# A change to a kernel

A Trainium2 kernel in Tile. Each change is traced through the code before it is run; then its result is given, and at the end why.

## The inputs

From the reference program:

~~~python
D_MODEL = 2048
BATCH = 1
SEQ = 256
DEPTH = 1
GRID_W = 64
CTX_LEN = 256
D_MIX = D_MODEL
HG_WIDTH = D_MIX // 2
HG_HEADS = 8
HG_DK = HG_WIDTH // HG_HEADS
HG_DV = HG_WIDTH // HG_HEADS
HG_CHUNK = 64
RG_WIDTH = D_MIX - HG_WIDTH
RG_BLOCKS = 8
RG_BW = RG_WIDTH // RG_BLOCKS
RG_CONV = 4
RG_C = 8.0
FFN_CONV = 3
D_FF = 11 * D_MODEL // 4
N_PROJ = 5 * HG_WIDTH + 2 * RG_WIDTH
EPS = 1e-6
kernel_name = "hybrid_hgrn2_rglru_dit_trunk"
_first_inputs = setup_inputs
_narrow_inputs = setup_inputs
~~~

The reference program's inputs, by name, type and shape:

~~~text
x: float32 [1, 256, 2048]
c: float32 [1, 2048]
ctx: float32 [1, 256, 2048]
c_ctx: float32 [2048]
w_mod: float32 [1, 2048, 12288]
b_mod: float32 [1, 12288]
norm_g: float32 [1, 4, 2048]
w_in: float32 [1, 2048, 7168]
hg_lower_bounds: float32 [1, 2, 1024]
hg_norm_g: float32 [1, 1024]
rg_conv_w: float32 [1, 4, 1024]
rg_conv_b: float32 [1, 1024]
rg_wa: float32 [1, 2, 8, 128, 128]
rg_ba: float32 [1, 2, 1024]
rg_wx: float32 [1, 2, 8, 128, 128]
rg_bx: float32 [1, 2, 1024]
rg_lambda: float32 [1, 2, 1024]
w_out: float32 [1, 2048, 2048]
ffn_w_up: float32 [1, 2048, 11264]
ffn_conv_w: float32 [1, 3, 11264]
ffn_conv_b: float32 [1, 11264]
ffn_w_down: float32 [1, 5632, 2048]
~~~

## The kernel

This version passes the check below. Parts that the changes do not touch are left out, as marked.

~~~python
from contextlib import ExitStack
import numpy as np
import concourse.bass as bass
import concourse.tile as tile
from concourse import mybir
from concourse._compat import with_exitstack
F32 = mybir.dt.float32
F32R = mybir.dt.float32r
U8 = mybir.dt.uint8
AF = mybir.ActivationFunctionType
OP = mybir.AluOpType
PSUM = bass.MemoryType.PSUM
D = 2048
KC = D // 128
T = 256
NH = 8
DFF = 11 * D // 4
NJ = DFF // 128
GW = 64
GR = T // GW
EPS = 1e-6
_SM = {}
# ... lines 23 to 27 left out
SMALL = _off
EARLY = [("rx", 0), ("rx", 1), ("rx", 2), ("zf", 0), ("zb", 0), ("v", 0)]
ORDER = [("q", 0), ("zf", 1), ("zb", 1), ("rx", 3), ("v", 1), ("q", 1),
# ... lines 31 to 37 left out
BASE = {"q": 0, "zf": 8, "zb": 16, "v": 24, "g": 32, "rx": 40, "rg": 48}
# ... lines 39 to 57 left out
):
# ... lines 59 to 61 left out
    def sub(t, off, dims):
        return bass.AP(tensor=t.tensor, offset=t.offset + off, ap=[list(t.ap[0])] + dims)
    cp = ctx.enter_context(tc.tile_pool(name="cp", bufs=1))
    wp = ctx.enter_context(tc.tile_pool(name="wp", bufs=1))
    mp = ctx.enter_context(tc.tile_pool(name="mp", bufs=2))
    psm = ctx.enter_context(tc.tile_pool(name="psm", bufs=3, space=PSUM))
    psl = ctx.enter_context(tc.tile_pool(name="psl", bufs=2, space=PSUM))
    pss = ctx.enter_context(tc.tile_pool(name="pss", bufs=1, space=PSUM))
    psx = ctx.enter_context(tc.tile_pool(name="psx", bufs=1, space=PSUM))
    def mbank():
        return psm.tile([128, 512], F32, name="mb", tag="mb")
    def lbank():
        return psl.tile([128, 512], F32, name="lv", tag="lv")
    turn = {"s": 0}
    def sbank(which=None):
        if which is None:
            which = turn["s"] = 1 - turn["s"]
        return pss.tile([128, 512], F32, name="sd", tag=f"sd{which}")
    def xbank():
        return psx.tile([128, 512], F32, name="xb", tag="xb")
    sm = cp.tile([128, SMALL], F32, name="sm")
    nc.sync.dma_start(sm, small)
    def P(name, k=0, n=1):
        o = _SM[name] + k
        return sm[:, o:o + n]
    ident = cp.tile([128, 128], F32, name="ident")
    masks = cp.tile([128, 7, 128], U8, name="masks")
    sel = cp.tile([4, 2], F32, name="sel")
    ones = cp.tile([128, 1], F32, name="ones")
    dve.memset(ones, 1.0)
    entries = []
    gens = []
# ... lines 94 to 96 left out
    H = 1024
    LATER = object()
    BACK = ("rg_all", "mod2_all", "mod2_sum", "norms", "mix_gen", "transposes", "gate2", "second_norm", "gate_rows",
            "first_norm")
    RING = 3
    DEPTH = 4
    LEAD = 2
    def add_entry(**e):
        e["half0"] = len(halves)
        e["nh"] = e.get("nh", 2)
        halves.extend((len(entries), h) for h in range(e["nh"]))
        entries.append(e)
    def fetch(upto=None):
        while state["fetch"] < (upto or len(entries)):
            j = state["fetch"]
            if j >= RING:
                e = entries[j - RING]
                if state["next"] <= j - RING if e["nh"] == 0 else state["split"] < e["half0"] + e["nh"]:
                    return
            fetched[j] = wp.tile([128, D], F32, name="wf", tag="wf", bufs=RING)
            n = entries[j]["nh"] * H or D
            nc.sync.dma_start(fetched[j][:, :n], entries[j]["src"])
            state["fetch"] += 1
    def split_to(k, lo=dve):
        while state["split"] <= min(k, len(halves) - 1):
            j, h = halves[state["split"]]
            if j not in fetched or (entries[state["next"]]["nh"] == 0 and j > state["next"] + 1):
                return
            wh = wp.tile([128, H], F32R, name="wh", tag="wh", bufs=DEPTH)
            wl = wp.tile([128, H], F32R, name="wl", tag="wl", bufs=DEPTH)
            w = fetched[j][:, h * H:(h + 1) * H]
            if entries[j].get("hi") == "dve":
                dve.tensor_copy(wh, w)
            else:
                act.activation(wh, w, AF.Copy)
            lo.tensor_tensor(wl, w, wh.bitcast(F32), op=OP.subtract)
            ring[state["split"]] = (wh, wl)
            state["split"] += 1
            fetch()
    def step(which=None):
        later = []
        for g in which or list(gens):
# ... lines 139 to 148 left out
    def alive(*names):
        return [g for g in gens if g.__name__ in names]
    def drain():
        while gens:
            step()
# ... lines 154 to 170 left out
    def run_group(n):
        i = state["next"]
        ps = [entries[i + b]["view"]() for b in range(n)]
        for kc in range(KC):
            for b in range(n):
                k = entries[i + b]["half0"]
                entries[i + b]["mmk"](ps[b], kc, lambda h: ring[k + h], kc)
        for b in range(n):
            entries[i + b]["done"]()
        state["next"] += n
    def tasks_after(gen):
        gens.insert(sum(g.__name__ not in BACK for g in gens), gen)
    def add_s1(src, h, n, after, view=None, hi="act", order=range(KC)):
        box = {}
        nt = n // 128
        per = KC // nt
        def start():
            box["ps"] = mbank()[:, :n] if view is None else view()
            return box["ps"]
        def mmk(ps, kc, get, i):
            wh, wl = get(kc // 8)
            w = slice(kc % 8 * 128, (kc % 8 + 1) * 128)
            hh, hl = h["hh"][:, kc, :n], h["hl"][:, kc, :n]
            pe.matmul(ps, wh[:, w], hh, start=(i == 0), stop=False)
            pe.matmul(ps, wh[:, w], hl, start=False, stop=False)
            pe.matmul(ps, wl[:, w], hh, start=False, stop=(i == KC - 1))
        def mm(c, get):
            if c == 0:
                start()
            for i in range(c * per, (c + 1) * per):
                mmk(box["ps"], order[i], get, i)
        def done():
            g = after(box["ps"])
            if g is not None:
                tasks_after(g)
        add_entry(src=src, nt=nt, mm=mm, mmk=mmk, view=start, done=done, hi=hi)
    pre = ExitStack()
    hp = tc.tile_pool(name="hp", bufs=1, side="right")
    hpool = hp.__enter__()
    h1 = {"hh": hpool.tile([128, KC, 512], F32R, name="hh"), "hl": hpool.tile([128, KC, 512], F32R, name="hl")}
    lp_ = tc.tile_pool(name="oyp", bufs=1)
    oyp = lp_.__enter__()
    oy = oyp.tile([128, KC, T], F32, name="oy")
    ot, yt = oy[:, :NH, :], oy[:, NH:, :]
    tp = pre.enter_context(tc.tile_pool(name="tp", bufs=1))
    xt = [oy.rearrange("p (k a) t -> p k (a t)", a=2), tp.tile([128, KC // 2, 512], F32, name="xt")]
    def xk(kc, n=1):
        h, k = divmod(kc, KC // 2)
        return xt[h][:, k:k + n, :] if n > 1 else xt[h][:, k, :]
    mod1 = {}
    def add_mod1(g, q, after, whole):
        rows = 2 if whole else 4
        def mm(c, get):
# ... lines 224 to 226 left out
            for k in range(4):
# ... lines 228 to 234 left out
                pe.matmul(ps, cc, wh[:, s], start=(q == 0 and k == 0), stop=False)
                pe.matmul(ps, cc, wl[:, s], start=False, stop=(q == 3 and k == 3))
        def done():
            if q == 3:
                tasks_after(after(mod1["ps"], sel if rows == 4 else ident[0:2, 0:2]))
        add_entry(src=wmod[g, q], nt=1, nh=0 if whole else 2, mm=mm, done=done)
    s1 = cp.tile([128, 2, KC], F32, name="s1")
    sh1 = cp.tile([128, 2, KC], F32, name="sh1")
    def mod1_sums(ps, sel):
        n = sel.shape[0]
        sb = tp.tile([4, 512], F32, name="msb", tag="msb", bufs=2)[0:n, :]
        act.activation(sb, ps[0:n, :], AF.Copy)
        yield
        if n == 4:
            yield
        for j in range(4):
            pe.matmul(ps[:, 2 * j:2 * j + 2], sb[:, j * 128:(j + 1) * 128], sel, start=True, stop=True)
        yield
        return ps[:, 0:8].rearrange("p (j w) -> p w j", w=2)
    def mod1_shift(g):
        def gen(ps, sel):
            v = yield from mod1_sums(ps, sel)
            b = P("bm", 4 * g, 4)[:, None, :].to_broadcast([128, 2, 4])
            dve.tensor_tensor(sh1[:, :, 4 * g:4 * g + 4], v, b, op=OP.add)
        return gen
    def mod1_scale(g):
        def h1_gen(ps, sel):
            v = yield from mod1_sums(ps, sel)
            b = P("bm", 16 + 4 * g, 4)[:, None, :].to_broadcast([128, 2, 4])
            g0 = P("g", 4 * g, 4)[:, None, :].to_broadcast([128, 2, 4])
            d = s1[:, :, 4 * g:4 * g + 4]
            dve.tensor_tensor(d, v, b, op=OP.add)
            dve.scalar_tensor_tensor(d, d, 1.0, g0, op0=OP.add, op1=OP.mult)
            if g:
                yield
            while not xdone:
                yield
            for kc in range(4 * g, 4 * g + 4):
                f = tp.tile([128, 512], F32, name="hf", tag="hf", bufs=2)
                for w in range(2):
                    t = slice(w * 256, (w + 1) * 256)
                    act.activation(h1["hh"][:, kc, t], xk(kc)[:, t], AF.Identity,
                                   bias=sh1[:, w, kc:kc + 1], scale=s1[:, w, kc:kc + 1])
                    (pool if 0 < g < 3 else dve).tensor_scalar(
                        f[:, t], xk(kc)[:, t], s1[:, w, kc:kc + 1], sh1[:, w, kc:kc + 1], op0=OP.mult, op1=OP.add)
                dve.tensor_tensor(h1["hl"][:, kc, :], f, h1["hh"][:, kc, :].bitcast(F32), op=OP.subtract)
# ... lines 281 to 285 left out
    def add_early(g, third):
        def mm(c, get):
            wh, wl = get(0)
            b = 2 * third + c
            if g == 0:
                early[b] = (mbank, mbank, mbank, lbank, lbank, xbank)[b]()
            for k in range(4):
                kc = 4 * g + k
                w = slice(c * 512 + k * 128, c * 512 + (k + 1) * 128)
                pe.matmul(early[b], wh[:, w], h1["hh"][:, kc, :], start=(kc == 0), stop=False)
                pe.matmul(early[b], wh[:, w], h1["hl"][:, kc, :], start=False, stop=False)
                pe.matmul(early[b], wl[:, w], h1["hh"][:, kc, :], start=False, stop=(kc == KC - 1))
        def done():
            if g == 3:
                for b in range(2 * third, 2 * third + 2):
                    name, i = EARLY[b]
                    tasks_after(rx_raw(i, early[b]) if name == "rx" else raw(name, early[b]))
        add_entry(src=wearly[g, third], nt=2, nh=1, mm=mm, done=done, after=("h1_gen",))
    due = iter((15, 17, 19, 23, 25, 27, 29, 31, 32, 32, 32, 32))
    todo = [(g, third) for g in range(4) for third in range(3)]
    n = next(due)
    for i in range(32):
        g, q = divmod(i, 4)
        g, kind = divmod(g, 2)
        add_mod1(4 * kind + g, q, (mod1_shift, mod1_scale)[kind](g), i < 16)
        while todo and n == i + 1:
            add_early(*todo.pop(0))
            n = next(due, None)
    n_start = len(entries)
    afters = {
        "rx": lambda b, ps: rx_raw(b, ps), "rg": lambda b, ps: rgate_gen(b, ps), "zf": lambda h, ps: z_gen(h, 0, ps),
        "zb": lambda h, ps: z_gen(h, 1, ps), "v": lambda h, ps: v_gen(h, ps), "q": lambda h, ps: q_gen(h, ps),
        "g": lambda h, ps: g_gen(h, ps)}
    for i, (name, b) in enumerate(ORDER):
        add_s1(win[i], h1, 512 if name in ("rx", "zf", "zb", "v") else 256,
               lambda ps, name=name, b=b: afters[name](b, ps), hi="dve" if name == "rg" else "act")
    n_close = len(entries) - 2
    n_g = len(entries)
    mix = {}
    last = [0, 1, 2, 3, 4, 5, 8, 9, 10, 11, 12, 13, 14, 15, 6, 7]
    for n in range(KC):
        add_s1(wout[n], mix, 256, lambda ps, n=n: out_gen(n, ps), order=last if n == 0 else range(KC))
    n_out = len(entries)
    h2 = {}
    upbox = {}
    def up_view(j, half):
        def f():
            upbox[j, half] = (mbank, lbank)[half]()[:, :T + 2]
            return upbox[j, half]
        return f
    for j in range(NJ):
        add_s1(wup[j], h2, T + 2, lambda ps: None, view=up_view(j, 0))
        add_s1(wup[NJ + j], h2, T + 2, lambda ps, j=j: up_gen(j), view=up_view(j, 1))
    n_up = len(entries)
    dn = {}
    def down_mm(half, kc, tb, wh, wl, ns=(0, 1)):
        ah, al = dn[half * NJ + kc]
        t = slice(tb * 128, (tb + 1) * 128)
        for a, w, first, last in ((ah, wh, True, False), (ah, wl, False, False), (al, wh, False, True)):
            for n in ns:
                s = slice(n * 512, (n + 1) * 512)
                pe.matmul(dn["ps" + str(half)][tb * 2 + n], a[:, t], w[:, s],
                          start=(kc == 0 and first), stop=(kc == NJ - 1 and last))
    def add_down(half, u):
        def mm(c, get):
            kc = 2 * u + c
            if u == 0 and c == 0:
                dn["ps" + str(half)] = [lbank(), lbank(), sbank(), sbank()] if half == 0 else \
                    [xbank(), mbank(), mbank(), mbank()]
            last = u >= NJ // 2 - 2 and half == 1
            if not last:
                for tb in range(2):
                    down_mm(half, kc, tb, *get(c))
                dn.pop(half * NJ + kc)
            elif u == NJ // 2 - 2:
                dn["w", c] = get(c)
            else:
                for ns in (((0, 1),), ((0,), (1,)))[c]:
                    for k in range(4):
                        down_mm(half, NJ - 4 + k, c, *(dn["w", k] if k < 2 else get(k - 2)), ns)
                    for n in ns:
                        final(c, n)
        def pre(c):
            k = half * NJ + 2 * u + c + 2
            if k < 2 * NJ:
                act_split(k)
        def done():
            if u == NJ // 2 - 1:
                if half == 0:
                    tasks_after(down_gen())
        add_entry(src=wdn[half, u], nt=2, mm=mm, done=done, pre=pre)
    for half in range(2):
        for u in range(NJ // 2):
            add_down(half, u)
    nc.sync.dma_start(sel, sel_d)
    fetch()
    def load_x(q):
        nc.sync.dma_start(xk(4 * q, 4), xs[:, 4 * q:4 * q + 4, :])
    load_x(0)
    nc.sync.dma_start(ident, ident_d)
    mf32 = tp.tile([128, 7 * 128], F32, name="mf32")
    cs = cp.tile([128, 2, KC], F32, name="cs")
    c4 = cp.tile([128, KC, 4], F32R, name="c4")
    sg = tp.tile([128, 32], F32, name="csg")
    act.activation(sg, P("c", 0, 32), AF.Sigmoid)
    dve.tensor_tensor(cs.rearrange("p w k -> p (w k)"), sg, P("c", 0, 32), op=OP.mult)
    cv = cs.rearrange("p w k -> p k w")
    c4v = c4.rearrange("p k (w s) -> p k w s", s=2)
    act.activation(c4v[:, :, :, 0], cv, AF.Copy)
    dve.tensor_tensor(c4v[:, :, :, 1], cv, c4v[:, :, :, 0].bitcast(F32), op=OP.subtract)
    lb = cp.tile([128, 2 * NH], F32, name="lb")
    oml = cp.tile([128, 2 * NH], F32, name="oml")
    sp4, sp8 = P("c", 0, 16), P("c", 16, 16)
    def gate_consts():
        ss_ = tp.tile([128, 16], F32, name="lbs")
        se = tp.tile([128, 16], F32, name="lbe")
        sr = tp.tile([128, 16], F32, name="lbr")
        la = tp.tile([128, 16], F32, name="la")
        lu = tp.tile([128, 16], F32, name="lu")
        lz = tp.tile([128, 16], F32, name="lz")
        lp = tp.tile([128, 16], F32, name="lp")
        lam = P("lam", 0, 16)
        act.activation(la, lam, AF.Abs)
        act.activation(lu, la, AF.Sigmoid, scale=-1.0)
        dve.tensor_tensor(ss_, P("lb", 0, 16), P("lb", 0, 16), op=OP.subtract)
        yield
# ... lines 412 to 423 left out
        for m in (13, 11, 9, 7, 5, 3, 1):
            dve.tensor_tensor(lp, lp, lu, op=OP.mult)
            dve.tensor_scalar(lp, lp, 2.0 / m, None, op0=OP.add)
            if m % 4 == 1:
                yield
        dve.tensor_tensor(lp, lp, lz, op=OP.mult)
        dve.tensor_scalar(la, lam, -1.0, 0.0, op0=OP.mult, op1=OP.max)
        dve.tensor_tensor(lp, lp, la, op=OP.add)
        dve.tensor_scalar(sp4, lp, 4.0, None, op0=OP.mult)
        dve.tensor_scalar(sp8, lp, -8.0, None, op0=OP.mult)
    dummy = cp.tile([128, 1], F32, name="dummy")
    def sqrt_table():
        act.activation(dummy, ones, AF.Sqrt)
    def rsqrt(dst, src, scale, t1, t2):
        dve.tensor_scalar(t1, src, scale, EPS, op0=OP.mult, op1=OP.add)
        act.activation(t2, t1, AF.Sqrt)
        dve.reciprocal(dst, t2)
        dve.tensor_tensor(t2, dst, dst, op=OP.mult)
        dve.scalar_tensor_tensor(t2, t2, -0.5, t1, op0=OP.mult, op1=OP.mult)
        dve.scalar_tensor_tensor(dst, t2, 1.5, dst, op0=OP.add, op1=OP.mult)
    rq = cp.tile([128, 3, 16], F32, name="rq")
    def token_sums(sqs, nb, bank=sbank):
        ps = bank()
        for b in range(nb):
            for i, sq in enumerate(sqs):
                pe.matmul(ps[:, b:b + 1], sq[:, b * 128:(b + 1) * 128], ones,
                          start=(i == 0), stop=(i == len(sqs) - 1))
        return ps[:, :nb]
    def spread(cols, nb, bank=sbank):
        ps = bank()
        for b in range(nb):
            pe.matmul(ps[:, b * 128:(b + 1) * 128], cols[:, b:b + 1].to_broadcast([128, 128]), ident,
                      start=True, stop=True)
        return ps[:, :nb * 128]
    xdone = []
    def first_norm():
        qs = tp.tile([128, 2, 512], F32, name="qs0")
        for q in range(4):
            if q < 3:
                load_x(q + 1)
            for i in range(4 * q, 4 * q + 4, 2):
                sq = tp.tile([128, 2, 512], F32, name="sq", tag="sq", bufs=2)
                act.activation(sq, xk(i, 2), AF.Square)
                if i:
                    dve.tensor_tensor(qs, qs, sq, op=OP.add)
                else:
                    dve.tensor_copy(qs, sq)
            yield
        dve.tensor_tensor(qs[:, 0, :], qs[:, 0, :], qs[:, 1, :], op=OP.add)
        nc.sync.dma_start(mf32, masks_d)
        yield
        yield
        sums = token_sums([qs[:, 0, :]], 4, lbank)
        yield
        c = rq[:, :, 0:4]
        rsqrt(c[:, 0, :], sums, 1.0 / D, c[:, 1, :], c[:, 2, :])
        yield
        pb = spread(c[:, 0, :], 4, lbank)
        yield
        rb0 = tp.tile([128, 512], F32, name="rb0")
        act.activation(rb0, pb, AF.Copy)
        for kc in range(KC):
            pool.tensor_tensor(xk(kc), xk(kc), rb0, op=OP.mult)
        xdone.append(1)
        yield from gate_consts()
    gens.append(first_norm())
    oyf = oy.rearrange("p k t -> p (k t)")
    def raw(name, ps):
        o = {"zf": 0, "zb": 512, "v": 1024}[name]
        act.activation(oyf[:, o:o + 512], ps, AF.Copy)
        raws[name] = oyf[:, o:o + 512]
        return
        yield
    fdone = set()
    def rx_raw(b, ps):
        if b < 7:
            o = {0: 8, 1: 6, 2: 14, 3: 12, 4: 6, 5: 14, 6: 6}[b] * T
            t = oyf[:, o:o + 512]
        else:
            while NH - 1 not in fdone:
                yield
            t = hq.tile([128, 2, 512], F32, name="f", tag="f", bufs=1)[:, 0, :]
        act.activation(raster(t[:, :T]), colmaj(ps[:, :T]), AF.Copy)
        act.activation(t[:, T:], ps[:, T:], AF.Copy)
        rgsrc[b] = t
    def raster(t):
        return t.rearrange("p (r w) -> p w r", r=GR)
    def colmaj(t):
        return t.rearrange("p (w r) -> p w r", r=GR)
    run(n_start)
    while alive("gen", "h1_gen", "raw", "rx_raw"):
        step()
    pool.tensor_copy(masks.rearrange("p l t -> p (l t)"), mf32)
    pre.close()
    gg1 = cp.tile([128, KC], F32, name="gg1")
    s2 = cp.tile([128, KC], F32, name="s2")
    sh2 = cp.tile([128, KC], F32, name="sh2")
    mod2 = {}
    def mod2_fetch(u):
        g, kc = divmod(u, KC)
        if 8 + g < 24 and u not in mod2:
            mod2[u] = mp.tile([128, 512], F32, name="wm", tag="wm", bufs=5)
            nc.sync.dma_start(mod2[u], wmod[8 + g, kc // 4][:, (kc % 4) * 512:(kc % 4 + 1) * 512])
    def mod2_acc(g, acc):
        for kc in range(KC):
            u = KC * g + kc
            for ahead in range(5):
                mod2_fetch(u + ahead)
            w = mod2.pop(u)
            cc = cs[:, 0, kc:kc + 1]
            if kc == 0:
                dve.tensor_scalar(acc, w, cc, None, op0=OP.mult)
            else:
                dve.scalar_tensor_tensor(acc, w, cc, acc, op0=OP.mult, op1=OP.add)
            yield
    def mod2_gen():
        for g in range(12):
            acc = mp.tile([128, 512], F32, name="macc", tag="macc", bufs=2)
            yield from mod2_acc(g, acc)
            gens.append(mod2_sum(g, acc))
    def mod2_sum(g, acc):
        yield
        yield
        yield
        ps = xbank()
        for j in range(4):
            pe.matmul(ps[:, j:j + 1], acc[:, j * 128:(j + 1) * 128], ones, start=True, stop=True)
        v = rq[:, 2, 8 + g % 2 * 4:12 + g % 2 * 4]
        act.activation(v, ps[:, 0:4], AF.Copy)
        yield
        kind, k0 = divmod(g, 4)
        k0 *= 4
        d = (gg1, sh2, s2)[kind][:, k0:k0 + 4]
        dve.tensor_tensor(d, v, P("bm", 32 + 4 * g, 4), op=OP.add)
        if kind == 0:
            dve.tensor_tensor(d, d, P("g", 16 + k0, 4), op=OP.mult)
        if kind == 2:
            dve.scalar_tensor_tensor(d, d, 1.0, P("g", 32 + k0, 4), op0=OP.add, op1=OP.mult)
    def mod2_all():
        g = mod2_gen()
        due = 0.0
        while True:
            i = state["next"]
            due += 1.1 if i < n_start + 12 else 1.3 if i < n_g - NH else 0.3 if i < n_g else 1.0
            while due >= 1:
                due -= 1
                try:
                    next(g)
                except StopIteration:
                    return
            yield
    ssq = cp.tile([128, 2 * NH], F32, name="ssq")
    hp2_cm = tc.tile_pool(name="hp2", bufs=1, side="right")
    hq = hp2_cm.__enter__()
    pc = hq.tile([128, 2, T], F32, name="pc")
    pool.memset(pc, 1.0)
    wgs = {}
    def wg_fetch(b):
        if b < NH:
            wgs[b] = hq.tile([128, 4, 128], F32, name="wg", tag="wg")
            nc.sync.dma_start(wgs[b], wgate[b])
    ydone = set()
    def rg_all():
        for b in range(NH):
            while b not in rgsrc:
                yield
            yield from rg_chain(b, rgsrc[b].rearrange("p (a t) -> p a t", a=2))
            ydone.add(b)
    def rg_chain(b, x):
        xh, xl, wh, wl = (hq.tile([128, 512], F32R, name=n, tag=n) for n in ("xh", "xl", "gh", "gl"))
        wg = wgs[b].rearrange("p a n -> p (a n)")
        act.activation(wh, wg, AF.Copy)
        pool.tensor_tensor(wl, wg, wh.bitcast(F32), op=OP.subtract)
        wg_fetch(b + 1)
        xc = hq.tile([128, 2, T], F32, name="xc", tag="xc")
        dve.tensor_scalar(xc, x, P("cw", 16 + b), P("cb", b), op0=OP.mult, op1=OP.add)
        for j, o, i in ((0, slice(2, T), slice(0, T - 2)), (1, slice(1, T), slice(0, T - 1)),
                        (3, slice(0, T - 1), slice(1, T))):
            dve.scalar_tensor_tensor(xc[:, :, o], x[:, :, i], P("cw", 8 * j + b), xc[:, :, o], op0=OP.mult, op1=OP.add)
            if j == 0:
                yield
        xf = xc.rearrange("p a t -> p (a t)")
        dve.tensor_copy(xh, xf)
        pool.tensor_tensor(xl, xf, xh.bitcast(F32), op=OP.subtract)
        yield
        yield
        for d in range(2):
            k = 8 * d + b
            r, iv, th, t = (hq.tile([128, 512], F32, name=n, tag=n) for n in ("r", "iv", "th", "t"))
            for w, dst, bn in ((0, r, "ba"), (1, iv, "bx")):
                pg = sbank()
                c = slice((2 * d + w) * 128, (2 * d + w + 1) * 128)
                pe.matmul(pg, wh[:, c], xh, start=True, stop=False)
                pe.matmul(pg, wh[:, c], xl, start=False, stop=False)
                pe.matmul(pg, wl[:, c], xh, start=False, stop=True)
                act.activation(dst, pg, AF.Sigmoid, bias=P(bn, k))
            yield
            act.activation(th, r, AF.Tanh, scale=sp4[:, k:k + 1])
            act.activation(r, r, AF.Exp, scale=sp8[:, k:k + 1])
            pool.tensor_tensor(iv, iv, xf, op=OP.mult)
            yield
            pool.tensor_scalar(r, r, 0.5, 0.5, op0=OP.mult, op1=OP.add)
            yield
            dve.scalar_tensor_tensor(t, th, 1.0, r, op0=OP.add, op1=OP.mult)
# ... lines 628 to 630 left out
            act.activation(th, th, AF.Sqrt)
            pool.tensor_tensor(r, r, iv, op=OP.mult)
            yield
            dve.scalar_tensor_tensor(th, th, -2.0, r, op0=OP.mult, op1=OP.mult)
            if d == 0:
                dve.tensor_tensor_scan(r[:, T:], t[:, T:], th[:, T:], 0.0, op0=OP.mult, op1=OP.add)
                dve.tensor_tensor_scan(yt[:, b, :], t[:, :T], th[:, :T], r[:, 511:512], op0=OP.mult, op1=OP.add)
            else:
                dve.tensor_tensor_scan(r[:, ::-1], t[:, ::-1], th[:, ::-1], 0.0, op0=OP.mult, op1=OP.add)
            yield
        pool.tensor_tensor(yt[:, b, :], yt[:, b, :], r[:, :T], op=OP.add)
    def rgate_gen(b, ps):
        while b not in ydone:
            yield
        gl = cp.tile([128, T], F32, name="gl", tag="gl", bufs=1)
        act.activation(raster(gl), colmaj(ps), AF.Gelu_apprx_tanh)
        yield
        pool.tensor_tensor(yt[:, b, :], yt[:, b, :], gl, op=OP.mult)
    wg_fetch(0)
    gens.append(rg_all())
    gens.append(mod2_all())
    hd = {}
    def z_gen(h, d, ps):
        if d == 0:
            hd[h] = {"f": hq.tile([128, 2, 512], F32, name="f", tag="f", bufs=1) if h else
                     oyf[:, :1024].rearrange("p (a t) -> p a t", a=2),
                     "k": hq.tile([128, 2, 512], F32, name="k", tag="k", bufs=2)}
        f, k = hd[h]["f"], hd[h]["k"]
        act.activation(k[:, d, :], ps, AF.Sigmoid, scale=-1.0)
        act.activation(f[:, d, :], ps, AF.Sigmoid)
        yield
        o, l = oml[:, 8 * d + h:8 * d + h + 1], lb[:, 8 * d + h:8 * d + h + 1]
        dve.tensor_scalar(f[:, d, :], f[:, d, :], o, l, op0=OP.mult, op1=OP.add)
        dve.tensor_scalar(k[:, d, :], k[:, d, :], o, None, op0=OP.mult)
    def v_gen(h, ps):
        if h:
            vt = hq.tile([128, 512], F32, name="vt", tag="vt")
            act.activation(vt, ps, AF.Copy)
            yield
        else:
            vt = ps
        pt = xbank()
        for j in range(4):
            pe.transpose(pt[:, j * 128:(j + 1) * 128], vt[:, j * 128:(j + 1) * 128], ident)
        v = hq.tile([128, 4, 128], F32, name="v", tag="v", bufs=2)
        act.activation(v.rearrange("p a b -> p (a b)"), pt, AF.Copy)
        hd[h]["v"] = v
    gens.append(z_gen(0, 0, raws["zf"]))
    gens.append(z_gen(0, 1, raws["zb"]))
    gens.append(v_gen(0, raws["v"]))
    def q_gen(h, ps):
        while h and h - 1 in hd:
            yield
        q = hq.tile([128, T], F32, name="q", tag="q")
        act.activation(q, ps, AF.Sigmoid)
        yield
        dve.tensor_tensor(q, q, ps, op=OP.mult)
        yield from tree(h, q)
    def tree(h, q):
        f, k, v = hd[h]["f"], hd[h]["k"], hd[h]["v"]
        qa = hq.tile([128, 2, T], F32, name="qa", tag="qa")
        ks = hq.tile([128, T], F32, name="ks", tag="kc", bufs=3)
        ad = hq.tile([128, 2, 128], F32, name="ad", tag="ad")
        dve.tensor_tensor(ks, k[:, 0, :T], k[:, 1, :T], op=OP.add)
        dve.tensor_tensor(qa, f[:, :, :T], q[:, None, :].to_broadcast([128, 2, T]), op=OP.mult)
        dve.tensor_tensor_scan(pc[:, 0, T - 2::-1], f[:, 0, 511:T:-1], ones.to_broadcast([128, T - 1]), 1.0,
                               op0=OP.mult, op1=OP.mult)
        dve.tensor_tensor_scan(pc[:, 1, 1:], f[:, 1, T:511], ones.to_broadcast([128, T - 1]), 1.0, op0=OP.mult, op1=OP.mult)
        pool.tensor_tensor(k[:, :, T:], k[:, :, T:], pc, op=OP.mult)
        yield
        yield
# ... lines 702 to 706 left out
        kc, qc = {}, {}
        def join(i):
            dve.copy_predicated(ad, masks[:, i:i + 1, :].to_broadcast([128, 2, 128]), levs.pop(i))
        levs = {}
        for i in range(10):
# ... lines 712 to 724 left out
            if i == 3:
                act.activation(ad.rearrange("p a b -> p (a b)"), first, AF.Copy)
            elif i % 2 and i > 3:
                join(i - 4)
                join(i - 3)
            if i < 7:
                kv = sub(k, 0, [[2 * hh, n], [512 + hh, 2], [1, hh]])
                qv = sub(qa, hh, [[2 * hh, n], [T - hh, 2], [1, hh]])
                kc[i] = hq.tile([128, T], F32, name="kc", tag="kc", bufs=3)
                qc[i] = hq.tile([128, T], F32, name="qc", tag="qc", bufs=3)
                for dst, src in ((kc[i], kv), (qc[i], sub(qa, T, [[2 * hh, n], [hh - T, 2], [1, hh]]))):
                    act.activation(dst.rearrange("p (n a i) -> p n a i", a=2, i=hh), src, AF.Copy)
                yield LATER
                if i == 3:
                    join(0)
                pool.tensor_tensor(kv, kv, sub(tt, 1, [[2, n], [ts - 1, 2], [0, hh]]), op=OP.mult)
                dve.tensor_tensor(qv, qv, sub(tt, 0, [[2, n], [ts + 1, 2], [0, hh]]), op=OP.mult)
                tn = hq.tile([128, 2, n], F32, name=f"tn{i}", tag=f"tn{i % 2}")
# ... lines 743 to 750 left out
        ax = q.rearrange("p (a b) -> p a b", a=2)
        act.activation(ax.rearrange("p a b -> p (a b)"), lev2[:, :T], AF.Copy)
        qv = sub(qa, 128, [[T - 128, 2], [1, 128]])
        dve.tensor_tensor(qv, qv, sub(tt, 0, [[ts + 1, 2], [0, 128]]), op=OP.mult)
# ... lines 755 to 760 left out
        ac = qa
        act.activation(ac.rearrange("p a b -> p (a b)"), pcx, AF.Copy)
        yield
        po = lbank()[:, :T]
        for b in range(2):
            t = slice(b * 128, (b + 1) * 128)
            for i, (vi, m) in enumerate(((2, ac[:, 0, t]), (3, ac[:, 1, t]), (b, ad[:, b, :]), (1 - b, ax[:, 1 - b, :]))):
                pe.matmul(po[:, t], v[:, vi, :], m, start=(i == 0), stop=(i == 3))
        act.activation(ot[:, h, :], po, AF.Copy)
        sq = qa[:, 0, :]
        act.activation(sq, po, AF.Square)
# ... lines 772 to 778 left out
    def head_norm(h0, n):
        s = slice(2 * h0, 2 * (h0 + n))
        rsqrt(rso[:, s], ssq[:, s], 1.0 / 128, rq[:, 0, s], rq[:, 1, s])
    rso = cp.tile([128, 2 * NH], F32, name="rso")
    def g_gen(h, ps):
        sg = cp.tile([128, T], F32, name="gl", tag="gl", bufs=1)
        act.activation(sg, ps, AF.Silu)
        while h not in normed:
            yield
        dve.scalar_tensor_tensor(ot[:, h, :], ot[:, h, :], P("hg", h), sg, op0=OP.mult, op1=OP.mult)
        pb = spread(rso[:, 2 * h:2 * h + 2], 2)
        dve.tensor_tensor(ot[:, h, :], ot[:, h, :], pb, op=OP.mult)
    normed, hdone = set(), set()
    def norms():
        while NH - 2 not in hdone:
            yield
        yield
        head_norm(0, NH - 1)
        normed.update(range(NH - 1))
        while NH - 1 not in hdone:
            yield
        yield
        head_norm(NH - 1, 1)
        normed.add(NH - 1)
    gens.append(norms())
    run(n_close)
    while alive("q_gen", "norms", "rg_all", "rgate_gen", "rx_raw"):
        step()
    hp2_cm.__exit__(None, None, None)
    mix_cm = tc.tile_pool(name="mixp", bufs=1)
    mixp = mix_cm.__enter__()
    mix["hh"] = mixp.tile([128, KC, T], F32R, name="mh")
    mix["hl"] = mixp.tile([128, KC, T], F32R, name="ml")
    def mix_split(k):
        a, b = (raster, colmaj) if k < NH else ((lambda x: x), (lambda x: x))
        hi, lo, v = a(mix["hh"][:, k, :]), a(mix["hl"][:, k, :]), b(oy[:, k, :])
        act.activation(hi, v, AF.Copy)
        (pool if k % 3 == 1 else dve).tensor_tensor(lo, v, hi.bitcast(F32), op=OP.subtract)
    def mix_gen():
        for k in (0, 1, 2, 3, 4, 5, 8, 9, 10, 11, 12, 13, 14, 15):
            mix_split(k)
            if k % 4 == 3:
                yield
    gens.append(mix_gen())
    run(n_g)
    while alive("g_gen", "mix_gen"):
        step()
    mix_split(6)
    mix_split(7)
    hp.__exit__(None, None, None)
    def transposes():
        for tb in range(2):
            for q in range(4):
                pt = sbank()
                for j in range(4):
                    pe.transpose(pt[:, j * 128:(j + 1) * 128], x1[:, 4 * q + j, tb * 128:(tb + 1) * 128], ident)
                act.activation(x1t[:, tb, q * 512:(q + 1) * 512], pt, AF.Copy)
                yield
    def act_split(k):
        kc = k % NJ
        ah, al = (ap_.tile([128, T], F32R, name=n, tag=n, bufs=4) for n in ("ah", "al"))
        act.activation(ah, actt[:, kc, :], AF.Copy)
        dve.tensor_tensor(al, actt[:, kc, :], ah.bitcast(F32), op=OP.subtract)
        dn[k] = (ah, al)
    def up_gen(j):
        while not normed2:
            yield
        t = upp.tile([128, 2, T], F32, name="ut", tag="ut", bufs=2)
        u = mp.tile([128, 512], F32, name="macc", tag="macc", bufs=2).rearrange("p (w t) -> p w t", w=2)
        b = upp.tile([128, 2, 2], F32, name="ub", tag="ub", bufs=2)
        for w in range(2):
            ch = w * NJ + j
            p = upbox.pop((j, w))
            dve.tensor_tensor(u[:, w, :], p[:, :T], rb2, op=OP.mult)
            dve.tensor_scalar(b[:, w, 0:1], p[:, T:T + 1], -1.0, None, op0=OP.mult)
            dve.scalar_tensor_tensor(b[:, w, 1:2], b[:, w, 0:1], fws[:, ch:ch + 1], P("fb", ch), op0=OP.mult, op1=OP.add)
            act.activation(t[:, w, :], u[:, w, :], AF.Identity, bias=b[:, w, 1:2], scale=P("fw", 2 * NJ + ch))
        yield
        for w in range(2):
            ch = w * NJ + j
            dve.scalar_tensor_tensor(t[:, w, 1:], u[:, w, :T - 1], P("fw", ch), t[:, w, 1:], op0=OP.mult, op1=OP.add)
            dve.scalar_tensor_tensor(t[:, w, :T - 1], u[:, w, 1:], P("fw", 4 * NJ + ch), t[:, w, :T - 1],
                                     op0=OP.mult, op1=OP.add)
            e = t[:, w, 0::T - 1]
            w02 = sub(sm, _SM["fw"] + ch, [[4 * NJ, 2]])
            dve.scalar_tensor_tensor(e, w02, b[:, w, 0:1], e, op0=OP.mult, op1=OP.add)
        yield
        act.activation(t[:, 0, :], t[:, 0, :], AF.Gelu_apprx_tanh)
        pool.tensor_tensor(actt[:, j, :], t[:, 0, :], t[:, 1, :], op=OP.mult)
    xq = ctx.enter_context(tc.tile_pool(name="xq", bufs=1, side="right"))
    h2_cm = tc.tile_pool(name="h2p", bufs=1, side="right")
    h2p = h2_cm.__enter__()
    x1 = xq.tile([128, KC, T], F32, name="x1")
    nc.sync.dma_start(x1, xr)
    op_cm = tc.tile_pool(name="op", bufs=1, side="right")
    opp = op_cm.__enter__()
    mg = oy
    sacc = opp.tile([128, T], F32, name="sacc")
    sqs = {}
    def out_gen(n, ps):
        sqs[n] = opp.tile([128, T], F32, name="sqm", tag="sqm", bufs=2) if n else sacc
        act.activation(sqs[n], ps, AF.Square)
        if 0 < n < KC - 1:
            pool.tensor_tensor(sacc, sacc, sqs[n], op=OP.add)
        if n < KC - 1:
            act.activation(mg[:, n, :], ps, AF.Identity, scale=gg1[:, n:n + 1])
        else:
            sqs["last"] = ps
        return
        yield
    run(n_out - 1)
    fws = masks.rearrange("p l t -> p (l t)").bitcast(F32)[:, :2 * NJ]
    pool.tensor_tensor(fws, P("fw", 0, 2 * NJ), P("fw", 2 * NJ, 2 * NJ), op=OP.add)
    pool.tensor_tensor(fws, fws, P("fw", 4 * NJ, 2 * NJ), op=OP.add)
    pool.tensor_scalar(fws, fws, -1.0, None, op0=OP.mult)
    h2["hh"] = h2p.tile([128, KC, T + 2], F32R, name="h2h")
    h2["hl"] = h2p.tile([128, KC, T + 2], F32R, name="h2l")
    v = sh2[:, :, None].to_broadcast([128, KC, 2])
    act.activation(h2["hh"][:, :, T:], v, AF.Copy)
    dve.tensor_tensor(h2["hl"][:, :, T:], v, h2["hh"][:, :, T:].bitcast(F32), op=OP.subtract)
    run(n_out)
    split_to(entries[n_out + 2]["half0"] - 2)
    sqrt_table()
    drain()
    rb = opp.tile([128, T], F32, name="rb2")
    c = rq[:, :, 0:2]
    rsqrt(c[:, 0, :], token_sums([sacc, sqs[KC - 1]], 2), 1.0 / D, c[:, 1, :], c[:, 2, :])
    pb = spread(c[:, 0, :], 2)
    def residual(eng, ks, r=rb):
        s = slice(ks[0], ks[-1] + 1)
        eng.tensor_tensor(mg[:, s, :], mg[:, s, :], r[:, None, :].to_broadcast([128, len(ks), T]), op=OP.mult)
        eng.tensor_tensor(x1[:, s, :], x1[:, s, :], mg[:, s, :], op=OP.add)
    def scaled(ks):
        for n in ks:
            act.activation(h2["hh"][:, n, :T], x1[:, n, :], AF.Identity, scale=s2[:, n:n + 1])
            dve.scalar_tensor_tensor(h2["hl"][:, n, :T], x1[:, n, :], s2[:, n:n + 1],
                                     h2["hh"][:, n, :T].bitcast(F32), op0=OP.mult, op1=OP.subtract)
    residual(dve, range(0, 1), pb)
    act.activation(rb, pb, AF.Copy)
    residual(pool, range(10, 13))
    residual(dve, range(1, 2))
    scaled(range(0, 1))
    act.activation(mg[:, KC - 1, :], sqs["last"], AF.Identity, scale=gg1[:, KC - 1:])
    residual(dve, range(2, 3))
    scaled(range(1, 2))
    residual(dve, range(3, 5))
    scaled(range(2, 3))
    split_to(entries[n_out + 2]["half0"] - 1, lo=pool)
    residual(pool, range(13, 16))
    residual(dve, range(5, 7))
    scaled(range(3, 5))
    residual(dve, range(7, 10))
    scaled(range(5, 16))
    for ks in (range(0, 4), range(4, 8), range(8, 12), range(12, 16)):
        s = slice(ks[0], ks[-1] + 1)
        act.activation(mg[:, s, :], x1[:, s, :], AF.Square)
        if ks[0]:
            pool.tensor_tensor(mg[:, 0:4, :], mg[:, 0:4, :], mg[:, s, :], op=OP.add)
        if ks[0] == 4:
            split_to(entries[n_out + 2]["half0"] + 0)
    qs = mp.tile([128, 512], F32, name="macc", tag="macc", bufs=2)
    pool.tensor_tensor(qs, mg[:, 0:2, :].rearrange("p k t -> p (k t)"), mg[:, 2:4, :].rearrange("p k t -> p (k t)"),
                       op=OP.add)
    normed2 = []
    def second_norm():
        yield
        yield
        yield
        c = rq[:, :, 2:4]
        rsqrt(c[:, 0, :], token_sums([qs[:, :T], qs[:, T:]], 2), 1.0 / D, c[:, 1, :], c[:, 2, :])
        yield
        act.activation(rb2, spread(c[:, 0, :], 2), AF.Copy)
        normed2.append(1)
    gens.append(second_norm())
    run_group(2)
    rb2 = cp.tile([128, T], F32, name="gl", tag="gl", bufs=1)
    op_cm.__exit__(None, None, None)
    mix_cm.__exit__(None, None, None)
    lp_.__exit__(None, None, None)
    ap_ = ctx.enter_context(tc.tile_pool(name="ap", bufs=1, reuse_waits="tile"))
    x1t = ap_.tile([128, 2, D], F32, name="x1t")
    actt = ap_.tile([128, NJ, T], F32, name="actt")
    x1f = x1.rearrange("p k t -> p (k t)")
    gacc = x1f[:, :D]
    up_cm = tc.tile_pool(name="upp", bufs=1, reuse_waits="tile")
    upp = up_cm.__enter__()
    run(n_out + 4)
    gens.append(transposes())
    run(n_out + 12)
    def gate2():
        due = 0.0
        for g in range(4):
            for _ in mod2_acc(12 + g, gacc[:, g * 512:(g + 1) * 512]):
                due += 2.0
                while due >= 1:
                    due -= 1
                    yield
    gens.append(gate2())
    run(n_up - 2)
    act_split(0)
    act_split(1)
    run(n_up)
    drain()
    up_cm.__exit__(None, None, None)
    h2_cm.__exit__(None, None, None)
    dp = ctx.enter_context(tc.tile_pool(name="dp", bufs=1, reuse_waits="tile"))
    gt = dp.tile([128, D], F32, name="gt")
    yg = dp.tile([128, 2, D], F32, name="yg")
    gr = yg[:, 1, :]
    st, base = rso[:, 0:8], rso[:, 8:10]
    def gate_rows():
        nc.sync.dma_start(gt, rows[0:1, :].to_broadcast([128, D]))
        nc.sync.dma_start(gr, rows[1:2, :].to_broadcast([128, D]))
        yield
        for n in range(4):
            s = slice(n * 512, (n + 1) * 512)
            ps = mbank()
            pe.matmul(ps, ones.to_broadcast([128, 128]), gacc[:, s], start=True, stop=True)
            dve.tensor_tensor(gt[:, s], ps, gt[:, s], op=OP.add)
            dve.scalar_tensor_tensor(gt[:, s], gt[:, s], -0.5, gr[:, s], op0=OP.mult, op1=OP.mult)
            yield
    def square(half, tb, n):
        sq = dp.tile([128, 512], F32, name="sqd", tag="sqd", bufs=2)
        k = tb * 4 + half * 2 + n
        act.activation(sq, dn["ps" + str(half)][tb * 2 + n], AF.Square, accum_out=st[:, k:k + 1])
    def gated(half, tb, n):
        s = slice(half * 1024 + n * 512, half * 1024 + (n + 1) * 512)
        dve.tensor_tensor(yg[:, tb, s], dn["ps" + str(half)][tb * 2 + n], gt[:, s], op=OP.mult)
    def down_gen():
        for i in range(4):
            gated(0, *divmod(i, 2))
            yield
            square(0, *divmod(i, 2))
        yield
        for tb in range(2):
            a = base[:, tb:tb + 1]
            dve.tensor_scalar(a, st[:, 4 * tb:4 * tb + 1], 1.0 / D, EPS, op0=OP.mult, op1=OP.add)
            dve.scalar_tensor_tensor(a, st[:, 4 * tb + 1:4 * tb + 2], 1.0 / D, a, op0=OP.mult, op1=OP.add)
    def final(tb, n):
# ... lines 1018 to 1031 left out
        for n in (3, 0, 1, 2):
            s = slice(n * 512, (n + 1) * 512)
            if n == 3:
                act.activation(yg[:, tb, s], yg[:, tb, s], AF.Identity, scale=r)
                pool.tensor_tensor(yg[:, tb, s], yg[:, tb, s], x1t[:, tb, s], op=OP.add)
            else:
                dve.scalar_tensor_tensor(yg[:, tb, s], yg[:, tb, s], r, x1t[:, tb, s],
                                         op0=OP.mult, op1=OP.add)
        for n in (0, 1, 2, 3):
            s = slice(n * 512, (n + 1) * 512)
            (nc.sync, act)[n % 2 * tb].dma_start(out[tb * 128:(tb + 1) * 128, s], yg[:, tb, s])
    sqrt_table()
    gens.append(gate_rows())
    run(len(entries))
    drain()
def _cols(a):
    a = np.asarray(a)
    return a.reshape(-1, 128).T
def _blocks(w):
    k, n = w.shape
    return w.reshape(k // 128, 128, n // 128, 128).transpose(2, 1, 0, 3).reshape(n // 128, 128, k)
def _layout(i):
# ... lines 1054 to 1057 left out
    small = np.concatenate([
        _cols(i["c"]), _cols(i["c_ctx"]), _cols(i["norm_g"]), _cols(i["b_mod"]), _cols(i["hg_lower_bounds"]),
        _cols(i["hg_norm_g"]), _cols(i["rg_conv_w"]), _cols(i["rg_conv_b"]), _cols(i["rg_ba"]),
        _cols(i["rg_bx"]), _cols(i["rg_lambda"]), _cols(i["ffn_conv_w"]), _cols(i["ffn_conv_b"])], axis=1)
    wmod = i["w_mod"][0].reshape(4, 4, 128, 24, 512).transpose(3, 0, 2, 1, 4).reshape(24, 4, 128, 2048)
    wdn = i["ffn_w_down"][0].reshape(NJ // 2, 2, 128, 2, 1024).transpose(3, 0, 2, 1, 4).reshape(2, NJ // 2, 128, 2048)
    wg = np.stack([i["rg_wa"][0], i["rg_wx"][0]], axis=1)
    wgate = wg.transpose(2, 3, 0, 1, 4).reshape(NH, 128, 4, 128)
    t = np.arange(128)
    xor = t[:, None] ^ t[None, :]
    masks = np.stack([(xor >= (1 << k)) & (xor < (2 << k)) for k in range(7)], axis=1)
    masks = masks.astype(np.float32).reshape(128, 7 * 128)
# ... lines 1070 to 1075 left out
    return dict(
        small=small, xs=chan(tok), xr=chan(x), rows=rows, wmod=wmod, wearly=wearly, win=win,
        wout=_blocks(i["w_out"][0]), wup=_blocks(i["ffn_w_up"][0]), wdn=wdn, wgate=wgate,
        ident=np.eye(128, dtype=np.float32), masks=masks, sel=sel)
_INS = ["small", "xs", "xr", "rows", "wmod", "wearly", "win", "wout", "wup", "wdn", "wgate", "ident", "masks", "sel"]
def kernel(**inputs):
    import concourse.bacc as _bacc
    import concourse.tile as _tile
    from concourse import mybir as _mybir
    from concourse.bass_utils import run_bass_kernel_spmd as _run
    laid = _layout({k: np.asarray(v) for k, v in inputs.items()})
    nc = _bacc.Bacc("TRN2", target_bir_lowering=False, num_devices=1)
    arrays, args = {}, []
    for name in _INS:
        a = np.ascontiguousarray(laid[name])
        arrays[f"in_{name}_dram"] = a
        args.append(nc.dram_tensor(f"in_{name}_dram", a.shape, _mybir.dt.from_np(a.dtype), kind="ExternalInput").ap())
    args.append(nc.dram_tensor("out_0_dram", (T, D), _mybir.dt.float32, kind="ExternalOutput").ap())
# ... lines 1094 to 1098 left out
~~~

## The check

Each version is built for the chip and then run in the instruction-level simulator with its race detector on. The run must end, and the outputs must be finite and agree with the reference within bounds. A version can fail by a data race, a semaphore race, a deadlock, NaN or inf, wrong values, a read of memory that it has not written, or a refusal by the build. The simulator fills memory that was never written with NaN and refuses most reads of bytes that still belong to an earlier tile. Tile gives a tile its slot at its first write; tiles of one tag take their slots in the order in which the code first writes them, while other ready work may be reordered; a deadlock over slots is found when the kernel is built.

## Change 1, to the kernel above

~~~diff
--- before.py
+++ after.py
@@ -519,28 +519,40 @@
     s2 = cp.tile([128, KC], F32, name="s2")
     sh2 = cp.tile([128, KC], F32, name="sh2")
     mod2 = {}
-    def mod2_fetch(u):
-        g, kc = divmod(u, KC)
-        if 8 + g < 24 and u not in mod2:
-            mod2[u] = mp.tile([128, 512], F32, name="wm", tag="wm", bufs=5)
-            nc.sync.dma_start(mod2[u], wmod[8 + g, kc // 4][:, (kc % 4) * 512:(kc % 4 + 1) * 512])
+    units = [(2 * p + d, kc) for p in range(6) for kc in range(KC) for d in range(2)]
+    units += [(g, kc) for g in range(12, 16) for kc in range(KC)]
+    def mod2_fetch(i):
+        if i < len(units) and i not in mod2:
+            g, kc = units[i]
+            mod2[i] = mp.tile([128, 512], F32, name="wm", tag="wm", bufs=4)
+            nc.sync.dma_start(mod2[i], wmod[8 + g, kc // 4][:, (kc % 4) * 512:(kc % 4 + 1) * 512])
+    def mod2_unit(i, acc, shared):
+        kc = units[i][1]
+        for ahead in range(4):
+            mod2_fetch(i + ahead)
+        w = mod2.pop(i)
+        cc = cs[:, 0, kc:kc + 1]
+        if shared and kc:
+            act.activation(w, w, AF.Copy, scale=cc)
+            pool.tensor_tensor(acc, acc, w, op=OP.add)
+        elif shared:
+            pool.tensor_scalar(acc, w, cc, None, op0=OP.mult)
+        elif kc == 0:
+            dve.tensor_scalar(acc, w, cc, None, op0=OP.mult)
+        else:
+            dve.scalar_tensor_tensor(acc, w, cc, acc, op0=OP.mult, op1=OP.add)
     def mod2_acc(g, acc):
         for kc in range(KC):
-            u = KC * g + kc
-            for ahead in range(5):
-                mod2_fetch(u + ahead)
-            w = mod2.pop(u)
-            cc = cs[:, 0, kc:kc + 1]
-            if kc == 0:
-                dve.tensor_scalar(acc, w, cc, None, op0=OP.mult)
-            else:
-                dve.scalar_tensor_tensor(acc, w, cc, acc, op0=OP.mult, op1=OP.add)
+            mod2_unit(KC * g + kc, acc, False)
             yield
     def mod2_gen():
-        for g in range(12):
-            acc = mp.tile([128, 512], F32, name="macc", tag="macc", bufs=2)
-            yield from mod2_acc(g, acc)
-            gens.append(mod2_sum(g, acc))
+        for p in range(6):
+            acc = [mp.tile([128, 512], F32, name="macc", tag="macc", bufs=3) for _ in range(2)]
+            for j in range(2 * KC):
+                mod2_unit(2 * KC * p + j, acc[j % 2], j % 2)
+                yield
+            for d in range(2):
+                gens.append(mod2_sum(2 * p + d, acc[d]))
     def mod2_sum(g, acc):
         yield
         yield
@@ -844,7 +856,7 @@
         while not normed2:
             yield
         t = upp.tile([128, 2, T], F32, name="ut", tag="ut", bufs=2)
-        u = mp.tile([128, 512], F32, name="macc", tag="macc", bufs=2).rearrange("p (w t) -> p w t", w=2)
+        u = mp.tile([128, 512], F32, name="macc", tag="macc", bufs=3).rearrange("p (w t) -> p w t", w=2)
         b = upp.tile([128, 2, 2], F32, name="ub", tag="ub", bufs=2)
         for w in range(2):
             ch = w * NJ + j
@@ -936,7 +948,7 @@
             pool.tensor_tensor(mg[:, 0:4, :], mg[:, 0:4, :], mg[:, s, :], op=OP.add)
         if ks[0] == 4:
             split_to(entries[n_out + 2]["half0"] + 0)
-    qs = mp.tile([128, 512], F32, name="macc", tag="macc", bufs=2)
+    qs = mp.tile([128, 512], F32, name="macc", tag="macc", bufs=3)
     pool.tensor_tensor(qs, mg[:, 0:2, :].rearrange("p k t -> p (k t)"), mg[:, 2:4, :].rearrange("p k t -> p (k t)"),
                        op=OP.add)
     normed2 = []
~~~

### Trace

1. Hunks in diff order.
 - `units`: a list of (g, kc). 12 groups are taken in six interleaved pairs, then groups 12 to 15 singly.
 - `mod2_fetch(i)`: indexed by position in `units`; tag `wm` goes from 5 to 4 buffers.
 - `mod2_unit`: new. It prefetches 4 ahead, then either the DVE path or an ACT plus Pool path for `shared`.
 - `mod2_acc`: now calls `mod2_unit(KC * g + kc, acc, False)`; its remaining caller is `gate2`.
 - `mod2_gen`: two `macc` accumulators per pair; two `mod2_sum` generators appended per pair.
 - `up_gen` and `qs`: tag `macc` goes from 2 to 3 buffers.

2. Space. Tiles of `wm` and `macc` are both [128, 512] F32, 2048 bytes per partition. Before: 5·2048 + 2·2048 = 14336. After: 4·2048 + 3·2048 = 14336. All three printed `macc` sites carry `bufs=3`, and `wm` has one site. Pool `mp` does not grow.

3. Indices. The comprehension nests p, kc, d, so entry 32p + 2kc + d is (2p + d, kc). First trips: i=0 is (0,0), i=1 is (1,0), i=2 is (0,1). In the middle, p=3, j=17: i=113 is (7,8), as d=1 and kc=8. Last: p=5, j=31: i=191 is (11,15). `acc[j % 2]` therefore receives group 2p + j%2, and `mod2_sum(2 * p + d, acc[d])` names that same group. `gate2` calls `mod2_acc(12 + g, ...)`: 16·12 = 192 is the first single entry (12,0), and 255 is (15,15). The list has 192 + 64 = 256 entries. The guard `i < len(units)` stops the prefetch at the end.

4. Prefetch dictionary. At i, entries i to i+3 are fetched and i is popped. Could a popped entry be fetched again? The next call begins at i+1, so no. After i=191, entries 192, 193 and 194 remain in `mod2`; `gate2` at 192 finds them and adds 195. The DMA source `wmod[8 + g, kc // 4]` with columns `(kc % 4) * 512` is the old expression, with largest index 8+15=23 of 24.

5. Slots of `wm`. Unit i demands entry i+3, the fourth live tile. Its slot can come from entry i-1, whose readers were written in the previous call. No future read is required: four slots for four live tiles. Between phases three tiles stay live, which is harmless.

6. Arithmetic. For d=0 the old DVE lines remain: kc=0 initialises with `tensor_scalar`, others accumulate. For d=1 and kc=0, the condition `shared and kc` is false, so `pool.tensor_scalar(acc, w, cc, ...)` writes all 512 columns: that is the first write, before any read of `acc`. For kc=1 to 15, `act.activation(w, w, AF.Copy, scale=cc)` scales in place and Pool adds. The sum is the same sixteen products. The values stay within ordinary fp32 error.

7. Operand legality. `cc` is a [128,1] F32 column of `cs`. The Trainium skill, on ScalarE, describes scale and bias as immediates or per-partition pointer operands, and says this does not depend on which table is read; it also lists copy among the functions filling every set. The printed kernel uses pointer scales with `AF.Identity`, `AF.Tanh` and `AF.Exp`, so whether the builder restricts Copy's scale is not shown. The page mentions special operand handling for Copy's id without stating a ban on a pointer scale. Nothing printed refuses it, and a residual doubt stays. The Pool operands (`w`, `acc`, `cc`) all lie in SBUF, so GpSimd's lack of PSUM access is not touched; `pool.tensor_scalar` with pointer scalars is already in `mod1_scale`.

8. Ordering. ACT rewrites `w` after the DMA and Pool reads it after ACT; the slot passes to another DMA only after Pool. All are accesses to a declared tile, so Tile records the dependencies and makes the semaphores. The Pool chain on `acc` keeps the same partitions in each step. No manual semaphore or critical section enters. PE's reads of `acc[1]` in `mod2_sum` depend on Pool's last write in the same way.

9. Slots of `macc`: the tight place. Pair 0 takes two slots, A0 and B0. At the next resume, both sums are appended and A1 is written with i=32 into the third slot. The following unit, i=33, first writes B1, and needs A0 or B0 free. Those are released by the matmuls of `mod2_sum`, which stand behind three yields. With about one unit per step, B1's first write is therefore placed in the code before the reads that release its slot. Does this form a cycle?

10. The release of A0 needs `mod2_sum(0)`'s four matmuls. They need A0's complete writes (units 0 to 30, already traced) and the `xb` slot. Earlier printed `xb` users, such as `v_gen`, transpose activations and copy them with ACT; they read nothing of `macc` or `gg1`. Hence the matmuls do not wait on B1. What waits on B1 is its own Pool additions, then up to four `wm` tiles held by them, and later mod2 units. `mod2_sum(0)` needs none of these. Other ready work may be reordered past the Pool write that lacks a slot, so the tree's Pool work and the PE work go on. The dependency runs from B1 back to sum 0 to pair 0, and ends there.

11. Would issue order on Pool close it after all? That would require B1's write to be emitted into the queue ahead of work that leads to sum 0. Slots are allotted while scheduling, so an instruction without a slot is not yet placed. The same shape repeats for pairs 2 to 5 with no new edge. Afterwards `qs` and `u` take `macc`, after the pairs' sums. This costs waiting time rather than a cycle, though it is the part most dependent on the scheduler.

12. Sums running together. `mod2_sum(2p)` and `(2p+1)` use `rq` columns 8 to 11 and 12 to 15 through `g % 2`, so they are disjoint. Each takes the single `xb` bank and copies it out before its yield; the second waits for that copy. Destinations in `gg1`, `sh2` and `s2` are separate slices.

13. Readers of the sums in code order. The count per next() remains 192, so `mod2_all` paces alike. Group 3 ends at unit 64, group 7 at 128 and group 11 at 192, as before; even groups end 16 units later, together with the odd partner. `sh2` is read after `run(n_out - 1)`, and group 7 already set that bound; group 6 now meets the same one. `out_gen(0)` needs group 0 at 32 rather than 16, and `out_gen(8)` needs group 2 at 64 rather than 48. Since the old order had to pass unit 128 before the end of the out phase, and that phase adds 1.0 per step over 15 entries of nt=2, unit 64 falls ahead of `out_gen(8)` unless `run` steps far more often there; `run` and part of `step` are left out. `s2` is read after `drain()`.

14. Weighing. No certain fault was found. The riskiest new access is B1's first write at i=33; `for j in range(4): pe.matmul(ps[:, j:j + 1], acc[...], ones, ...)` closes it, since those matmuls need only finished pair 0. Second comes Copy with a pointer scale, a possible build refusal. The forecast is a pass, with a slot deadlock as the main alternative.

Verdict before the run: it passes the check (chance of passing: 73 in 100).

### Result

The version deadlocked.

~~~text
DeadlockException: Deadlock detected!
Tile macc_2181 (needed by I-2238, InstTensorScalarPtr from kernel.py::539) is waiting for a slot of tag 'macc' (without tag= or offset=, a tile's tag is its name) of pool 'mp' (bufs=3); all of that tag's slots are held by macc_1186, macc_1187, macc_2180.
Tile wm_2317 (needed by I-2318, InstDMACopy from kernel.py::528) is waiting for a slot of tag 'wm' (without tag= or offset=, a tile's tag is its name) of pool 'mp' (bufs=4); all of that tag's slots are held by wm_2128, wm_2182, wm_2259, wm_2285.
If the tiles on a line above must be live at the same time, raise bufs= for their tag or give some of them another tag.
  line 1106, in kernel: with _tile.TileContext(nc) as tc:
~~~

## Trying a fix

The message says `macc_2181` has no slot: the three are held by `macc_1186` and `macc_1187`, pair 0, and `macc_2180`, pair 1's first accumulator. Its first write I-2238 is unit 33's `pool.tensor_scalar`. The code writes it before the `mod2_sum` matmuls, behind three yields, that last read pair 0. Step 9 saw that order; steps 10 and 11 wrongly cleared it. Work behind the blocked Pool write likely leads to those matmuls; the full route rests partly on left-out lines. `bufs=3` for two accumulators per pair set it off. A repair must let both new accumulators start while both old ones live: four slots. Taking the fourth from `wm`, with prefetch 3, keeps the space and the interleaving.

~~~diff
--- before.py
+++ after.py
@@ -525,9 +525,9 @@
         if i < len(units) and i not in mod2:
             g, kc = units[i]
-            mod2[i] = mp.tile([128, 512], F32, name="wm", tag="wm", bufs=4)
+            mod2[i] = mp.tile([128, 512], F32, name="wm", tag="wm", bufs=3)
             nc.sync.dma_start(mod2[i], wmod[8 + g, kc // 4][:, (kc % 4) * 512:(kc % 4 + 1) * 512])
     def mod2_unit(i, acc, shared):
         kc = units[i][1]
-        for ahead in range(4):
+        for ahead in range(3):
             mod2_fetch(i + ahead)
         w = mod2.pop(i)
@@ -548,5 +548,5 @@
     def mod2_gen():
         for p in range(6):
-            acc = [mp.tile([128, 512], F32, name="macc", tag="macc", bufs=3) for _ in range(2)]
+            acc = [mp.tile([128, 512], F32, name="macc", tag="macc", bufs=4) for _ in range(2)]
             for j in range(2 * KC):
                 mod2_unit(2 * KC * p + j, acc[j % 2], j % 2)
@@ -857,5 +857,5 @@
             yield
         t = upp.tile([128, 2, T], F32, name="ut", tag="ut", bufs=2)
-        u = mp.tile([128, 512], F32, name="macc", tag="macc", bufs=3).rearrange("p (w t) -> p w t", w=2)
+        u = mp.tile([128, 512], F32, name="macc", tag="macc", bufs=4).rearrange("p (w t) -> p w t", w=2)
         b = upp.tile([128, 2, 2], F32, name="ub", tag="ub", bufs=2)
         for w in range(2):
@@ -949,5 +949,5 @@
         if ks[0] == 4:
             split_to(entries[n_out + 2]["half0"] + 0)
-    qs = mp.tile([128, 512], F32, name="macc", tag="macc", bufs=3)
+    qs = mp.tile([128, 512], F32, name="macc", tag="macc", bufs=4)
     pool.tensor_tensor(qs, mg[:, 0:2, :].rearrange("p k t -> p (k t)"), mg[:, 2:4, :].rearrange("p k t -> p (k t)"),
                        op=OP.add)
~~~

Pair 1 takes the third and fourth slots, and pair 2 begins at unit 64, long after pair 0's sums are written in the code. The space remains 3·2048 + 4·2048 = 14336 bytes. Each `wm` fetch can reuse unit i-1's slot, whose readers come earlier in the code. The remaining risk is a deadlock or an uninitialised `gg1` read hidden by the first fault, or Copy with a pointer scale; a pass is the likelier outcome. Chance of passing: 85 in 100.

The patched version passed the check.

The run confirms that the build and the race check accept four `macc` and three `wm` slots; the patched version was not run on a chip. The patch cures the fault. It gives up one `wm` buffer and one fetch of prefetch depth, and no run tested those `wm` hunks alone. "A repair must let both new accumulators start while both old ones live: four slots" is too strong: holding `mod2_gen` until the pair's sums are written should also break the cycle.

## Why change 1 failed

The rule comes from the message and the order of the code: where one tag's next first writes precede the reads that release its old tiles, the tag needs slots for both sets, or the stall can reach those reads. Here it can do so through the Pool work behind the blocked write. That work includes `rg_chain`'s `xl`, which its gate matmuls read; likely its stall holds back the PE work ahead of the sums. The message does not name that edge.

The old kernel had two slots but took one per group, so a group's sum was written long before its slot was wanted again. With four slots, pair 1 starts without a release, and pair 2 wants pair 0's slots at unit 64, when the code has already written pair 0's sums.

On a chip. The build stops while the instructions are being ordered, so no program exists and nothing reaches a chip.

The trace in hindsight. Step 9 found the place and asked "Does this form a cycle?"; steps 10 and 11 answered wrongly. Step 10 says "`mod2_sum(0)` needs none of these" and that "the tree's Pool work and the PE work go on", as if work behind a blocked instruction could always pass it. Step 11 rests on the same assumption when it concludes that the order costs "waiting time rather than a cycle". Step 10 did follow the stalled Pool writes into the `wm` tiles that they hold, but neither step went on to the prefetch DMA that waits for those tiles. Step 14 repeats the error where it says that the matmuls "need only finished pair 0".

Step 5 is false where it says "No future read is required: four slots for four live tiles". The reader of an odd unit is written, but it cannot run until `macc` has a slot. By the order of the fetches, the stalled units 33, 35 and 37 pin three of the four slots, and at about one unit per step the fetch of unit 39 is written before the sums. Counting the three `yield` lines against that pace would have shown it.

Step 4's indices and step 9's slot order hold. Step 7's doubt about Copy with a pointer scale falls away for this check: the patched version keeps that line and passes.

To carry over. When accumulators become paired under one tag, count the slots at the next pair's first write against where the code writes the reads that release the old pair. If those reads come later, follow the work behind the stalled writes, and follow the stalled writes into every other tag whose tiles they hold, prefetch DMAs included.
